# A change to a kernel

A Trainium2 kernel in raw Bass. Each change is traced through the code before it is run; then its result is given, and at the end why.

## The inputs

From the reference program:

~~~python
D_MODEL = 1024
BATCH = 1
SEQ = 1024
DEPTH = 1
DEC_BATCH = 8
DEC_SEQ = 8
PAST_LEN = 2048
PAGE_SIZE = 128
N_HEADS = 8
QK_NOPE = 64
QK_ROPE = 32
V_HEAD = 64
Q_LORA = 384
KV_LORA = 256
D_ATTN = N_HEADS * V_HEAD
D_CONV = D_MODEL // 2
CONV_WIDTH = 31
D_MIX = D_ATTN + D_CONV
D_IN = Q_LORA + KV_LORA + QK_ROPE + 2 * D_CONV
N_MEM = 256
X_HEADS = 4
X_HEAD_DIM = D_MODEL // X_HEADS
D_FF = 2816
FFN_CONV_WIDTH = 3
ROPE_THETA = 10000.0
EPS = 1e-6
Q_BLOCK = 128
NEG_INF = -1e30
ATTN_SCALE = (QK_NOPE + QK_ROPE) ** -0.5
X_SCALE = X_HEAD_DIM ** -0.5
kernel_name = 'hymba_mla_conformer_memxattn_convglu_step'
~~~

The reference program's inputs, by name, type and shape:

~~~text
x_prompt: float32 [1, 1024, 1024]
x_sample: float32 [8, 8, 1024]
cache_kv_latent: float32 [1, 160, 128, 256]
cache_k_rope: float32 [1, 160, 128, 32]
cache_mem_k: float32 [1, 8, 256, 4, 256]
cache_mem_v: float32 [1, 8, 256, 4, 256]
state_conv: float32 [1, 8, 30, 512]
state_ffn_conv: float32 [1, 8, 2, 2816]
page_table: int32 [8, 16]
mem_prompt: float32 [1, 256, 1024]
w_in: float32 [1, 1024, 1696]
g_q_a: float32 [1, 384]
w_q_b: float32 [1, 384, 768]
g_kv_a: float32 [1, 256]
w_uk: float32 [1, 256, 8, 64]
w_uv: float32 [1, 256, 8, 64]
w_dw: float32 [1, 31, 512]
b_dw: float32 [1, 512]
g_cln: float32 [1, 512]
b_cln: float32 [1, 512]
w_out: float32 [1, 1024, 1024]
g_mem: float32 [1, 1024]
w_xq: float32 [1, 1024, 1024]
w_xk: float32 [1, 1024, 1024]
w_xv: float32 [1, 1024, 1024]
w_xo: float32 [1, 1024, 1024]
w_up: float32 [1, 1024, 5632]
w_fdw: float32 [1, 3, 2816]
b_fdw: float32 [1, 2816]
w_down: float32 [1, 2816, 1024]
g_pre_mix: float32 [1, 1024]
g_post_mix: float32 [1, 1024]
g_pre_x: float32 [1, 1024]
g_post_x: float32 [1, 1024]
g_pre_ffn: float32 [1, 1024]
g_post_ffn: float32 [1, 1024]
~~~

## The kernel

This version passes the check below. Parts that the changes do not touch are left out, as marked.

~~~python
from contextlib import ExitStack
import concourse.bass as bass
from concourse import mybir
P = 128
F32 = mybir.dt.float32
F32R = mybir.dt.float32r
I32 = mybir.dt.int32
ALU = mybir.AluOpType
ACT = mybir.ActivationFunctionType
AX_X = mybir.AxisListType.X
D_MODEL, SEQ, DEC_B, DEC_S = 1024, 1024, 8, 8
PAST, PAGE = 2048, 128
HEADS, NOPE, ROPE, VH = 8, 64, 32, 64
Q_LORA, KV_LORA, D_CONV, CONV_W = 384, 256, 512, 31
XH, XD, N_MEM = 4, 256, 256
D_FF, FFN_W = 2816, 3
EPS = 1e-6
SAMPLE = DEC_B * DEC_S
T = SEQ + SAMPLE
KD = D_MODEL // P
KQ, KC, KU, KF = Q_LORA // P, KV_LORA // P, D_CONV // P, D_FF // P
PAGES = PAST // PAGE
PARTS = P // PAGES
PER_ROW = PAGE // PARTS
QT = SEQ // P
SCALE = float(NOPE + ROPE) ** -0.5
X_SCALE = float(XD) ** -0.5
CHUNKS = [(0, 512), (512, 512), (1024, SAMPLE)]
THIRD = 384
# ... lines 30 to 35 stand in the diff
             ("w_dw", KU * CONV_W), ("w_fdw", KF * FFN_W)]
VEC_AT, _n = {}, 0
for _name, _size in VEC_SIZES:
    VEC_AT[_name] = _n
    _n += _size
N_VEC = _n
def region(ps, s):
    return ps[:, 3 * s:3 * s + 3, :].rearrange("p a b -> p (a b)")[:, 0:T]
def thirds(ps, s):
    return lambda at, n: ps[:, 3 * s + at // THIRD, 0:n]
def pieces(ps, s):
    return [(ps[:, 3 * s:3 * s + 2, 0:THIRD], 0, 2 * THIRD, 2),
            (ps[:, 3 * s + 2:3 * s + 3, 0:T - 2 * THIRD], 2 * THIRD, T - 2 * THIRD, 1)]
def piece(ap, at, n, a):
    return ap[:, at:at + n].rearrange("p (a c) -> p a c", a=a)
def vec(K, name, j):
    a = VEC_AT[name] + j
    return K.vecs[:, a:a + 1]
# ... lines 54 to 58 left out
    def sem(what):
        made.append(ctx.enter_context(nc.semaphore(f"{stage}_{what}")))
        return made[-1]
    return sem
def norm_stage(nc, K, name, src, n_k, width, gain, dst, dim, add_to=None, center=False, bias=None, func=None,
               store=None, split=None, prefetch=False):
    chunks = CHUNKS if width == T else [(0, width)]
    with ExitStack() as ctx:
        sq = ctx.enter_context(nc.sbuf_tensor(f"{name}_sq", [P, 2, width], F32))
        acc = ctx.enter_context(nc.sbuf_tensor(f"{name}_acc", [P, width], F32))
        rstd = ctx.enter_context(nc.sbuf_tensor(f"{name}_rstd", [P, width], F32))
        if split is not None:
            whole = ctx.enter_context(nc.sbuf_tensor(f"{name}_whole", [P, 2, width], F32))
        sem = semaphores(nc, ctx, name)
        summed, mean_ready, centered = sem("summed"), sem("mean_ready"), sem("centered")
        squared, sq_added, total_ready, rooted = sem("squared"), sem("sq_added"), sem("total_ready"), sem("rooted")
        rstd_ready, scaled, done, stored = sem("rstd_ready"), sem("scaled"), sem("done"), sem("stored")
# ... lines 76 to 80 left out
        def _(act):
            if center:
                act.wait_ge(centered, n_k)
            for k in range(n_k):
                if k >= 2:
                    act.wait_ge(sq_added, k - 1)
                nc.scalar.activation(sq[:, k % 2, :], src[:, k, :], ACT.Square).then_inc(squared, 1)
# ... lines 88 to 110 left out
        def _(dve):
            if center:
                nc.vector.tensor_copy(acc[:, :], src[:, 0, :]).then_inc(summed, 1)
                for k in range(1, n_k):
                    dve.wait_ge(summed, k)
                    nc.vector.tensor_tensor(acc[:, :], acc[:, :], src[:, k, :], ALU.add).then_inc(summed, 1)
                dve.wait_ge(mean_ready, 1)
                for k in range(n_k):
                    nc.vector.scalar_tensor_tensor(src[:, k, :], mean_total, -1.0 / dim, src[:, k, :],
                                                   ALU.mult, ALU.add).then_inc(centered, 1)
            dve.wait_ge(squared, 1)
            nc.vector.tensor_copy(acc[:, :], sq[:, 0, :]).then_inc(sq_added, 1)
            for k in range(1, n_k):
                dve.wait_ge(squared, k + 1)
                dve.wait_ge(sq_added, k)
                nc.vector.tensor_tensor(acc[:, :], acc[:, :], sq[:, k % 2, :], ALU.add).then_inc(sq_added, 1)
            dve.wait_ge(rooted, 1)
            nc.vector.reciprocal(rstd[:, :], rstd[:, :]).then_inc(rstd_ready, 1)
            dve.wait_ge(rstd_ready, 1)
            def low_half(k):
                dve.wait_ge(hi_ready, k + 1)
                nc.vector.tensor_tensor(split[1][:, k, :], whole[:, k % 2, :], split[0][:, k, :].bitcast(F32),
                                        ALU.subtract).then_inc(done, 1)
            for k in range(n_k):
# ... lines 135 to 143 left out
                elif add_to is None:
                    nc.vector.scalar_tensor_tensor(dst[:, k, :], src[:, k, :], vec(K, gain, k), rstd[:, :],
                                                   ALU.mult, ALU.mult).then_inc(done if func is None else scaled, 1)
                else:
                    nc.vector.scalar_tensor_tensor(src[:, k, :], src[:, k, :], vec(K, gain, k), rstd[:, :],
                                                   ALU.mult, ALU.mult).then_inc(scaled, 1)
                    dve.wait_ge(scaled, k + 1)
                    nc.vector.tensor_tensor(dst[:, k, :], add_to[:, k, :], src[:, k, :], ALU.add).then_inc(done, 1)
        @block.sync
        def _(sp):
            if prefetch:
                load_units(sp, K, 1)
            if store is not None:
                sp.wait_ge(done, n_k)
                sp.wait_ge(stored, 16 * store(sp, stored))
        if prefetch:
            @block.gpsimd
            def _(pool):
# ... lines 162 to 173 stand in the diff
        for s in range(2):
            pool.wait_ge(K.unit_in[s], 16 * j + 16)
            pool.wait_ge(K.unit_used[s], j)
            pool.sem_inc(K.may_split, 1)
            nc.gpsimd.tensor_copy(K.w_hi[:, s, :], K.raw[:, s, :]).then_inc(K.hi_done[s], 1)
            pool.wait_ge(K.hi_done[s], j + 1)
            nc.gpsimd.tensor_tensor(K.w_lo[:, s, :], K.raw[:, s, :], K.w_hi[:, s, :].bitcast(F32), ALU.subtract
                                    ).then_inc(K.split_done[s], 1)
def feed(nc, K, block, pairs, last):
    n = pairs - 1 if last else pairs
    @block.sync
    def _(sp):
        load_units(sp, K, n)
    @block.gpsimd
    def _(pool):
        split_units(nc, pool, K, n)
    return n
def accumulate(nc, K, out, slot, hi, lo, first=True, last=True, tiles=range(KD), chunks=THIRDS):
    for k, tile in enumerate(tiles):
        w_hi, w_lo = (w[:, slot, tile * P:(tile + 1) * P] for w in (K.w_hi, K.w_lo))
        for p, (w, x) in enumerate(((w_hi, hi), (w_hi, lo), (w_lo, hi))):
            for at, n in chunks:
                mm = nc.tensor.matmul(out(at, n), w, x(k, at, n), start=first and k == 0 and p == 0,
                                      stop=last and k == len(tiles) - 1 and p == 2)
    return mm
def linear_stage(nc, K, name, dst, n_f, halves, src=None, last=True):
    n = n_f // 2
    hi, lo = halves
    with ExitStack() as ctx:
        sem = semaphores(nc, ctx, name)
        copied = [sem(f"copied{s}") for s in range(2)]
        hi_made, lo_made = sem("hi_made"), sem("lo_made")
        block = ctx.enter_context(nc.Block())
        fed = feed(nc, K, block, n, last)
        used, base = K.unit_used, K.pair
# ... lines 209 to 213 left out
        def _(pe):
            def unit(i, s):
                pe.wait_ge(copied[s], i)
                pe.wait_ge(K.split_done[s], i + (base + 1))
                accumulate(nc, K, thirds(K.ps, s), s, x_hi, x_lo).then_inc(used[s], 1)
            if src is not None:
                pe.wait_ge(K.split_done[0], base + 1)
                for k in range(KD):
                    pe.wait_ge(lo_made, k + 1)
# ... lines 223 to 234 left out
        def _(act):
# ... lines 236 to 238 left out
            with act.Fori(0, n) as i:
                act.wait_ge(used[0], i + (base + 1))
                for acc, at, n_at, a in pieces(K.ps, 0):
                    ins = nc.scalar.activation(dst[:, bass.ds(2 * i, 1), at:at + n_at].rearrange(
# ... lines 243 to 245 left out
        def _(dve):
# ... lines 247 to 251 left out
            with dve.Fori(0, n) as i:
                dve.wait_ge(used[1], i + (base + 1))
                for acc, at, n_at, a in pieces(K.ps, 1):
                    ins = nc.vector.tensor_copy(dst[:, bass.ds(2 * i + 1, 1), at:at + n_at].rearrange(
# ... lines 256 to 259 left out
def conv_taps(nc, K, dve, tapped, base, first, last):
    for t in range(first, last):
# ... lines 262 to 266 left out
        scale, done = vec(K, "w_dw", k * CONV_W + w), 2 * (t - base)
        if w == 0:
            bias = vec(K, "b_dw", k)
# ... lines 270 to 279 left out
def front_stage(nc, K, A, halves, gate, sq, x_rstd, q_rstd):
    hi, lo = halves
# ... lines 282 to 285 left out
    with ExitStack() as ctx:
        sem = semaphores(nc, ctx, "front")
# ... lines 288 to 290 left out
        hi_made, lo_made, squared, summed = (sem(w) for w in ("hi_made", "lo_made", "squared", "summed"))
        set_up, total_ready, rooted, rstd_ready = (sem(w) for w in ("set_up", "total_ready", "rooted", "rstd_ready"))
        scaled, normed, products, rotated, gated, gate_scaled, stored, tapped = (
            sem(w) for w in ("scaled", "normed", "products", "rotated", "gated", "gate_scaled", "stored", "tapped"))
        block = ctx.enter_context(nc.Block())
        used = K.unit_used
# ... lines 297 to 382 left out
        def _(act):
            def raw(n, u):
                act.wait_ge(used[u % 2], u // 2 + 1)
                for acc, at, w, a in pieces(K.ps, u % 2):
                    if u == PE_KEY:
                        ins = nc.scalar.activation(piece(K.kh[64:128, :], at, w, a), acc[64:128], ACT.Identity)
# ... lines 389 to 538 left out
    for to, rows in ((latents, K.A.cache_c), (ropes[:, :], K.A.cache_pe)):
# ... lines 540 to 542 left out
def prompt_attention_stage(nc, K):
    with ExitStack() as ctx:
        def sb(what, shape):
            return ctx.enter_context(nc.sbuf_tensor(f"mla_{what}", shape, F32))
        sem = semaphores(nc, ctx, "mla")
        TILES, BANK = HEADS * QT, 4
# ... lines 549 to 584 left out
        turn = K.ps[:, 4:6, :].rearrange("p a b -> p (a b)")
# ... lines 586 to 870 left out
def paged_attention_stage(nc, K):
    with ExitStack() as ctx:
        def sb(what, shape, dt=F32):
            return ctx.enter_context(nc.sbuf_tensor(f"paged_{what}", shape, dt))
        sem = semaphores(nc, ctx, "paged")
# ... lines 876 to 918 left out
        last = K.ps[:, 7, :]
# ... lines 920 to 1169 left out
def out_stage(nc, K, halves, rstd, mem_k, mem_v):
    hi, lo = halves
    with ExitStack() as ctx:
        def sb(what, shape, dt=F32):
            return ctx.enter_context(nc.sbuf_tensor(f"out_{what}", shape, dt))
        sem = semaphores(nc, ctx, "out")
# ... lines 1176 to 1180 left out
        mem_hi, mem_lo = (sb(f"mem_{x}", [P, KD, N_MEM], F32R) for x in ("hi", "lo"))
# ... lines 1182 to 1184 left out
        hi_made, lo_made, m_out, squared, summed, total_ready, rooted, rstd_ready = (
            sem(x) for x in ("hi_made", "lo_made", "m_out", "squared", "summed", "total_ready", "rooted", "rstd_ready"))
# ... lines 1187 to 1190 left out
        scaled, added, x_squared, x_hi_made, x_lo_made, x_total, x_rooted, x_rstd = (
            sem(x) for x in ("scaled", "added", "x_squared", "x_hi_made", "x_lo_made", "x_total", "x_rooted", "x_rstd"))
        kv_out, v_turned, v_out, stored = (sem(x) for x in ("kv_out", "v_turned", "v_out", "stored"))
        block = ctx.enter_context(nc.Block())
        used, base = K.unit_used, K.pair
# ... lines 1196 to 1296 left out
            def tile(k):
                act.wait_ge(added, k + 1)
                nc.scalar.activation(hi[:, k, :], K.x[:, k, :], ACT.Identity, scale=vec(K, "g_pre_x", k)
                                     ).then_inc(x_hi_made, 1)
                if k >= 2:
                    act.wait_ge(x_total, k - 1)
                nc.scalar.activation(sq[:, k % 2, :], K.x[:, k, :], ACT.Square).then_inc(x_squared, 1)
                if k + OLD < KD:
                    act.dma_start(old[:, k % OLD, :], K.A.x_t[:, k + OLD, :]).then_inc(old_in[k % OLD], 16)
# ... lines 1306 to 1343 left out
            def low_half(k):
                dve.wait_ge(x_hi_made, k + 1)
                nc.vector.scalar_tensor_tensor(lo[:, k, :], K.x[:, k, :], vec(K, "g_pre_x", k), hi[:, k, :].bitcast(F32),
                                               ALU.mult, ALU.subtract).then_inc(x_lo_made, 1)
# ... lines 1348 to 1400 left out
def prompt_cross_stage(nc, K, halves, rstd, mem_k, mem_v, xo, xq_sample):
    with ExitStack() as ctx:
        def sb(what, shape):
            return ctx.enter_context(nc.sbuf_tensor(f"xp_{what}", shape, F32))
        sem = semaphores(nc, ctx, "xp")
# ... lines 1406 to 1411 left out
        hi, lo = halves
        base, used = K.pair, K.unit_used
# ... lines 1414 to 1418 left out
        turn = K.ps[:, 5, :].rearrange("p (n c) -> p n c", n=2)
        fed = feed(nc, K, block, XH, True)
# ... lines 1421 to 1430 left out
            def project(h, s, first, last):
                if first == 0:
                    pe.wait_ge(q_odd_set if s == 0 else q_kept, h + s)
                    pe.wait_ge(K.split_done[s], h + (base + 1))
                mm = accumulate(nc, K, thirds(K.ps, 0), s, lambda k, at, n: hi[:, first + k, at:at + n],
                                lambda k, at, n: lo[:, first + k, at:at + n], first=first == 0, last=last == KD,
                                tiles=list(range(first, last)))
                if last == KD:
                    mm.then_inc(used[s], 1)
# ... lines 1440 to 1477 left out
        def _(act):
            def keep_q(h):
                act.wait_ge(used[0], h + (base + 1))
                act.wait_ge(q_set, h)
                for acc, at, n, a in pieces(K.ps, 0):
                    ins = nc.scalar.activation(piece(q_next, at, n, a), acc, ACT.Identity)
# ... lines 1484 to 1488 left out
            def exp(h, i):
                act.wait_ge(top_ready, h * QT + i + 1)
                act.wait_ge(turned, h * QT + max(i - 1, 0))
                nc.scalar.activation(prob[:, i % 2, :], score(i), ACT.Exp, bias=neg_top[:, i:i + 1],
                                     scale=X_SCALE, accum_out=den[:, i:i + 1]).then_inc(exped, 1)
# ... lines 1494 to 1513 left out
        def _(dve):
# ... lines 1515 to 1519 left out
            def set_q_odd(h):
                dve.wait_ge(used[1], h + (base + 1))
                for acc, at, n, a in pieces(K.ps, 0):
                    ins = nc.vector.tensor_tensor(piece(q[:, 1, :], at, n, a), acc, piece(rstd, at, n, a), ALU.mult)
# ... lines 1524 to 1560 left out
def sample_cross_stage(nc, K, xo, xq_sample):
    with ExitStack() as ctx:
        def sb(what, shape):
            return ctx.enter_context(nc.sbuf_tensor(f"xs_{what}", shape, F32))
        sem = semaphores(nc, ctx, "xs")
        R, SIDE = XH * DEC_S, 4
# ... lines 1567 to 1604 left out
        def _(pe):
# ... lines 1606 to 1615 left out
            def turn(g):
# ... lines 1617 to 1670 left out
        def _(dve):
            nc.vector.memset(qd[:, :, :, :], 0.0).then_inc(cleared, 1)
            for g in range(GROUPS):
# ... lines 1674 to 1679 left out
                nc.vector.reciprocal(inv[:, g:g + 1], den[:, g:g + 1]).then_inc(inv_ready, 1)
# ... lines 1681 to 1683 left out
                nc.vector.tensor_copy(prob_t[:, g, :, :].rearrange("p n r -> p (n r)"), K.ps[:, TURN_BANK, 0:2 * P]
                                      ).then_inc(turned_copied, 1)
                dve.wait_ge(feature_major, g + 1)
                for h in range(XH):
                    f = slice(2 * h, 2 * h + 2)
                    at = SEQ + g * SIDE * DEC_S
                    nc.vector.tensor_copy(
                        xo[:, f, at:at + SIDE * DEC_S].rearrange("p f (q s) -> p f q s", q=SIDE),
# ... lines 1692 to 1700 stand in the diff
        sem = semaphores(nc, ctx, "ffn")
        g_prompt = sb("g_prompt", [P, FPAD + SEQ])
        g_sample = sb("g_sample", [P, DEC_B, FPAD + DEC_S])
        hist = sb("hist", [P, KF, DEC_B, FPAD])
        last = sb("last", [P, KF, 1 + DEC_B, FPAD])
# ... lines 1706 to 1718 stand in the diff
            return i * 3 + (base - 1 + which)
# ... lines 1720 to 1729 stand in the diff
                for s in range(2):
                    pe.wait_ge(g_copied if s == 0 else multiplied, f * 4 if s == 0 else f)
                    pe.wait_ge(added, outs)
                    pe.wait_ge(K.split_done[s], j + 1)
                    accumulate(nc, K, thirds(K.ps, s), s, lambda k, at, n: hi[:, k, at:at + n],
                               lambda k, at, n: lo[:, k, at:at + n]).then_inc(used[s], 1)
            def down(f, j, outs):
                pe.wait_ge(hid_made, f)
                for t in range(KD):
                    if t < 2:
                        pe.wait_ge(g_copied if t == 0 else multiplied, f * 4 + 4 if t == 0 else f + 1)
                    else:
                        pe.wait_ge(added, outs + t - 1)
                    if t % DOWN_F == 0:
                        pe.wait_ge(K.split_done[t // DOWN_F], j + 1)
                    mm = accumulate(nc, K, thirds(K.ps, t % 2), t // DOWN_F, lambda k, at, n: hid_hi[:, k, at:at + n],
                                    lambda k, at, n: hid_lo[:, k, at:at + n],
                                    tiles=[2 * (t % DOWN_F), 2 * (t % DOWN_F) + 1])
# ... lines 1748 to 1779 stand in the diff
                                     ).then_inc(g_copied, 1)
                nc.scalar.activation(g_sample[:, :, FPAD:], K.ps[:, 2, SEQ % THIRD:T % THIRD].rearrange(
# ... lines 1782 to 1793 stand in the diff
            up(1, pair(0, 2))
            high_half(1, 1, 0)
            with act.Fori(1, STEPS) as i:
                up(2 * i, pair(i, 0))
# ... lines 1798 to 1810 stand in the diff
                                      g_sample[:, :, DEC_S:]).then_inc(kept, 1)
                for w in range(FFN_W):
                    scale = K.vecs[:, bass.ds(f * FFN_W + (VEC_AT["w_fdw"] + w), 1)]
                    in_p, in_s = g_prompt[:, w:w + SEQ], g_sample[:, :, w:w + DEC_S]
                    if w == 0:
                        dve.wait_ge(multiplied, f)
                        bias = K.vecs[:, bass.ds(f + VEC_AT["b_fdw"], 1)]
                        nc.vector.tensor_scalar(conv[:, 0:SEQ], in_p, scale, bias, ALU.mult, ALU.add
                                                ).then_inc(tap_done, 1)
                        nc.vector.tensor_scalar(conv_s, in_s, scale, bias, ALU.mult, ALU.add).then_inc(tap_done, 1)
                        continue
                    dve.wait_ge(tap_done, f * 6 + (2 * w - 1))
                    nc.vector.scalar_tensor_tensor(conv[:, 0:SEQ], in_p, scale, conv[:, 0:SEQ], ALU.mult, ALU.add
                                                   ).then_inc(tap_done, 1)
                    dve.wait_ge(tap_done, f * 6 + 2 * w)
# ... lines 1826 to 1831 stand in the diff
                    ins = nc.vector.tensor_tensor(piece(hid, at, n, a), acc, piece(conv, at, n, a), ALU.mult)
                ins.then_inc(multiplied, 1)
            def low_half(f, slot):
                dve.wait_ge(hid_hi_made, f + 1)
                nc.vector.tensor_tensor(hid_lo[:, slot, :], hid[:, :], hid_hi[:, slot, :].bitcast(F32), ALU.subtract
                                        ).then_inc(hid_made, 1)
            def add_down(outs):
                for t in range(KD):
                    dve.wait_ge(down_done, outs + t + 1)
                    for acc, at, n, a in pieces(K.ps, t % 2):
# ... lines 1842 to 1852 stand in the diff
                dve.wait_ge(added, i * KD - KD)
                up(2 * i, pair(i, 0))
                add_down(i * KD - KD)
# ... lines 1856 to 1865 stand in the diff
    with ExitStack() as top:
        def sb(stack, name, shape, dt=F32, side="left"):
            return stack.enter_context(nc.sbuf_tensor(name, shape, dt, side=side))
        K.ps = top.enter_context(nc.psum_tensor("ps", [P, 8, 512], F32))
        K.unit_in, K.hi_done, K.split_done, K.unit_used = (
            [top.enter_context(nc.semaphore(f"{x}{s}")) for s in range(2)]
            for x in ("unit_in", "hi_done", "split_done", "unit_used"))
        K.may_split, K.may_fetch = (top.enter_context(nc.semaphore(x)) for x in ("may_split", "may_fetch"))
        K.pair = K.fed = 0
        K.x = sb(top, "x", [P, KD, T])
        K.w_raw_in = top.enter_context(nc.semaphore("w_raw_in"))
        K.gathered = [top.enter_context(nc.semaphore(f"gathered{s}")) for s in range(2)]
        K.raw = sb(top, "raw", [P, 2, KD * P])
        K.w_hi, K.w_lo = (sb(top, n, [P, 2, KD * P], F32R) for n in ("w_hi", "w_lo"))
        K.vecs = sb(top, "vecs", [P, N_VEC])
        K.ident, K.ones, K.causal = (sb(top, n, [P, P]) for n in ("ident", "ones", "causal"))
        K.pages, K.part, K.page_rows = (sb(top, n, [P, DEC_B], I32) for n in ("pages", "part", "page_rows"))
        K.eps = sb(top, "eps", [P, 1])
        def halves_of_x(stack, name):
            return [sb(stack, f"{name}_{h}", [P, KD, T], F32R, "right") for h in ("hi", "lo")]
        with ExitStack() as mixer:
# ... lines 1887 to 1890 left out
            with ExitStack() as taps:
# ... lines 1892 to 1894 left out
                with ExitStack() as front:
                    h = halves_of_x(front, "h")
                    front_stage(nc, K, A, h, sb(front, "gate", [P, T]), sb(front, "sq", [P, 2, T]),
                                sb(front, "x_rstd", [P, T]), sb(front, "q_rstd", [P, T]))
# ... lines 1899 to 1903 left out
        with ExitStack() as cross:
            with ExitStack() as keys:
                mem_k = sb(keys, "mem_k", [P, KD, N_MEM], F32, "right")
                mem_v = sb(keys, "mem_v", [P, 2, D_MODEL], F32, "right")
                xq_sample = sb(keys, "xq_sample", [P, KD, SAMPLE], F32, "right")
                with ExitStack() as proj:
                    rstd = sb(proj, "rstd", [P, T], F32, "right")
                    h = halves_of_x(proj, "hx")
                    out_stage(nc, K, h, rstd, mem_k, mem_v)
# ... lines 1913 to 1931 stand in the diff
    "ffn_state_t": [P, KF, 1 + DEC_B, FPAD], "mem_k_t": [P, KD, N_MEM], "mem_v_t": [P, 2, D_MODEL],
}
def kernel(**inputs):
    import numpy as np
    import concourse.bacc as bacc
    from concourse.bass_utils import run_bass_kernel_spmd
    a = {k: np.asarray(v) for k, v in inputs.items()}
# ... lines 1939 to 1941 left out
    def tiles(m):
# ... lines 1943 to 1968 left out
    units = [tiles(np.concatenate([*glu[:KU - 1], wc, wpe, wpe, wpe, swapped(wpe), wq, glu[KU - 1]], axis=1)),
# ... lines 1970 to 1979 left out
    up = np.stack([tiles(gate), tiles(value)], axis=1)
# ... lines 1981 to 1994 left out
    A, arrays = Names(), {}
# ... lines 1996 to 1998 left out
        A.__dict__[name] = nc.dram_tensor(f"in_{name}", arr.shape, mybir.dt.from_np(arr.dtype),
                                          kind="ExternalInput").ap()
    for name, shape in OUTS.items():
        A.__dict__[name] = nc.dram_tensor(f"out_{name}", shape, F32, kind="ExternalOutput").ap()
# ... lines 2003 to 2008 left out
    ffn = r["ffn_state_t"].transpose(2, 3, 1, 0).reshape(1 + DEC_B, FPAD, D_FF)
# ... lines 2010 to 2018 left out
~~~

## The check

Each version is built for the chip and then run in the instruction-level simulator with its race detector on. The run must end, and the outputs must be finite and agree with the reference within bounds. A version can fail by a data race, a semaphore race, a deadlock, NaN or inf, wrong values, a read of memory that it has not written, or a refusal by the build. The simulator fills memory that was never written with NaN and refuses most reads of bytes that still belong to an earlier tile. The race detector takes semaphore waits and drains, with what follows from them, as order. Queue order serves between TensorE's matmuls and transposes, except in the row-tile case below; on another engine it does not order a compute instruction's write after an earlier compute instruction's read, whatever the distance. It also counts as data races, when nothing orders them, two engines on one PSUM bank and 32-partition quadrant, reads included; two matmuls from different row tiles of one tiling mode into one bank and quadrant; and two Pool instructions in which different Q7 cores both read or both write the same 16 partitions, the cores being counted from each operand's start partition. A wait on an engine's compute instruction covers its earlier compute instructions. Most reads of SBUF or PSUM bytes last written under another tensor's name are refused, padding included.

## Change 1, to the kernel above

~~~diff
--- before.py
+++ after.py
@@ -30,6 +30,7 @@
 THIRDS = [(0, THIRD), (THIRD, THIRD), (2 * THIRD, T - 2 * THIRD)]
 CPAD, FPAD = CONV_W - 1, FFN_W - 1
 DOWN_F = 4
+END = [(0, 448), (448, 448), (896, T - 896)]
 VEC_SIZES = [("g_pre_mix", KD), ("g_post_mix", KD), ("g_pre_x", KD), ("g_post_x", KD),
              ("g_pre_ffn", KD), ("g_post_ffn", KD), ("g_mem", KD), ("g_q_a", KQ), ("g_kv_a", KC),
              ("b_dw", KU), ("g_cln", KU), ("b_cln", KU), ("b_fdw", KF),
@@ -162,12 +163,12 @@
                 split_units(nc, pool, K, 1)
     if prefetch:
         K.fed += 1
-def load_units(sp, K, n):
-    with sp.Fori(K.fed, K.fed + n) as j:
+def load_units(sp, K, n, at=0, back=0):
+    with sp.Fori(K.fed + at, K.fed + at + n) as j:
         for s in range(2):
             sp.wait_ge(K.split_done[s], j)
             sp.sem_inc(K.may_fetch, 1)
-            sp.dma_start(K.raw[:, s, :], K.A.units[bass.ds(2 * j + s, 1)].rearrange("a p c -> p (a c)")
+            sp.dma_start(K.raw[:, s, :], K.A.units[bass.ds(2 * j + (s - back), 1)].rearrange("a p c -> p (a c)")
                          ).then_inc(K.unit_in[s], 16)
 def split_units(nc, pool, K, n):
     with pool.Fori(K.fed, K.fed + n) as j:
@@ -1692,9 +1693,13 @@
                         out_acc()[:, f, :].rearrange("p f (q r) -> p f q r", q=SIDE)[:, :, :, h * DEC_S:(h + 1) * DEC_S]
                     ).then_inc(out, 1)
     K.fed += 1
-def ffn_stage(nc, K, halves, y):
+def ffn_stage(nc, K, xo, halves):
     hi, lo = halves
+    xz = y = xo
     STEPS = KF // 2
+    SPLIT = 2 * THIRD
+    PASS_PAIRS = KD // 2
+    AB = [(0, SPLIT), (SPLIT, T - SPLIT)]
     with ExitStack() as ctx:
         def sb(what, shape, dt=F32):
             return ctx.enter_context(nc.sbuf_tensor(f"ffn_{what}", shape, dt))
@@ -1706,13 +1711,51 @@
         conv = sb("conv", [P, T])
         hid = sb("hid", [P, T])
         hid_hi, hid_lo = sb("hid_hi", [P, 2, T], F32R), sb("hid_lo", [P, 2, T], F32R)
+        rstd, pick = sb("rstd", [P, T]), sb("pick", [P, P])
+        sq2, sqb = sb("sq2", [P, 2, SPLIT]), sb("sqb", [P, T - SPLIT])
+        sqs = [hid[:, 0:SPLIT], g_prompt[:, FPAD:FPAD + SPLIT], sq2[:, 0, :], sq2[:, 1, :]]
+        sqbs = [sqb[:, :], last[:, :, :, :].rearrange("p a b w -> p (a b w)")[:, 0:T - SPLIT]]
+        z_sum = conv
+        hi_made, lo_made, z_out, z_squared, z_summed, z_total, z_rooted, z_rstd = (
+            sem(x) for x in ("hi_made", "lo_made", "z_out", "z_squared", "z_summed", "z_total", "z_rooted", "z_rstd"))
+        z_scaled, x_added, x_hi_made, x_lo_made, x_squared, x_summed, x_part, x_total, x_rooted, x_rstd = (
+            sem(x) for x in ("z_scaled", "x_added", "x_hi_made", "x_lo_made", "x_squared", "x_summed", "x_part",
+                             "x_total", "x_rooted", "x_rstd"))
+        picked, g_scaled, conv_scaled = sem("picked"), sem("g_scaled"), sem("conv_scaled")
         hist_in, padded, g_copied, tap_done, kept, acted, multiplied, stored = (
             sem(x) for x in ("hist_in", "padded", "g_copied", "tap_done", "kept", "acted", "multiplied", "stored"))
         hid_hi_made, hid_made, down_done, added = (sem(x) for x in ("hid_hi_made", "hid_made", "down_done", "added"))
+        end_done, end_added, end_squared, end_summed, end_rooted, end_rstd, end_scaled, end_out = (
+            sem(x) for x in ("end_done", "end_added", "end_squared", "end_summed", "end_rooted", "end_rstd",
+                             "end_scaled", "end_out"))
         block = ctx.enter_context(nc.Block())
         conv_s = conv[:, SEQ:T].rearrange("p (b s) -> p b s", b=DEC_B)
-        base, n_pairs = K.pair, 3 * STEPS
+        z_base, base, n_pairs = K.pair, K.pair + 2 * PASS_PAIRS, 3 * STEPS
         used = K.unit_used
+        end_r, END_BANKS = conv, 6
+        end_tiles = [(c, t, at, n) for c, (at, n) in enumerate(END) for t in range(KD)]
+        def z_unit(p, u):
+            return z_base + p * PASS_PAIRS + u // 2
+        def z_banks(p, u):
+            return slice(2 * (u % 2), 2 * (u % 2) + 2) if p == 0 else slice(3 * (u % 2) + 2, 3 * (u % 2) + 3)
+        def z_acc(p, u):
+            n = THIRD if p == 0 else T - SPLIT
+            return K.ps[:, z_banks(p, u), 0:n]
+        def token_tile(t, k, p):
+            at, n = AB[p]
+            return t[:, k, at:at + n].rearrange("p (a c) -> p a c", a=2 - p)
+        def z_total_at(p):
+            return K.ps[:, 6:8, 0:THIRD] if p == 0 else K.ps[:, 2:3, 0:T - SPLIT]
+        def x_sq(k, p):
+            if p == 0:
+                return sqs[k % 4]
+            return sqs[k % 4 // 2][:, k % 2 * THIRD:k % 2 * THIRD + T - SPLIT]
+        X_SUMS = [[(0, 512, 6, 0), (512, 256, 7, 0)], [(0, 192, 2, 320), (192, 128, 5, 320)]]
+        X_PART = [sqs[2], sqs[3]]
+        def end_sq(m, n):
+            return hid[:, (m % 2) * END[0][1]:(m % 2) * END[0][1] + n]
+        def end_total(c):
+            return K.ps[:, END_BANKS + c % 2, 0:END[c][1]]
         def pair(i, which):
             if isinstance(i, int) and i == 0:
                 return base + (0 if which == 0 else 1)
@@ -1720,10 +1763,14 @@
         @block.sync
         def _(sp):
             sp.dma_start(hist[:, :, :, :], K.A.state_ffn_t).then_inc(hist_in, 16)
-            load_units(sp, K, n_pairs - 1)
+            load_units(sp, K, PASS_PAIRS - 1)
+            load_units(sp, K, PASS_PAIRS + n_pairs, PASS_PAIRS - 1, KD)
             sp.wait_ge(kept, 2 * KF)
             sp.dma_start(K.A.ffn_state_t, last[:, :, :, :]).then_inc(stored, 16)
-            sp.wait_ge(stored, 16)
+            for c, (at, n) in enumerate(END):
+                sp.wait_ge(end_out, (c + 1) * KD)
+                sp.dma_start(K.A.y_t[:, :, at:at + n], K.x[:, :, at:at + n]).then_inc(stored, 16)
+            sp.wait_ge(stored, 16 + 16 * len(END))
         @block.tensor
         def _(pe):
             def up(f, j, outs):
@@ -1748,32 +1795,112 @@
                     mm.then_inc(down_done, 1)
                     if t % DOWN_F == DOWN_F - 1:
                         nc.tensor.drain().then_inc(used[t // DOWN_F], 1)
-            up(0, pair(0, 0), 0)
+            def project(p, u):
+                s = u % 2
+                pe.wait_ge(K.split_done[s], z_unit(p, u) + 1)
+                if u >= 2:
+                    pe.wait_ge(z_out, p * KD + u - 1)
+                for k in range(KD):
+                    if p == 0 and u == 0:
+                        pe.wait_ge(lo_made, k + 1)
+                    mm = accumulate(nc, K, lambda at, n: K.ps[:, z_banks(p, u).start + at // THIRD % 2, 0:n], s,
+                                    lambda _, at, n: hi[:, k, at:at + n], lambda _, at, n: lo[:, k, at:at + n],
+                                    first=k == 0, last=k == KD - 1, tiles=[k], chunks=THIRDS[0:2] if p == 0 else THIRDS[2:3])
+                mm.then_inc(used[s], 1)
+            def z_statistic(p):
+                at, n = AB[p]
+                pe.wait_ge(z_summed, p * (KD - 1) + KD - 1)
+                if p == 1:
+                    pe.wait_ge(z_out, 2 * KD)
+                for c in range(2 - p):
+                    w = n // (2 - p)
+                    mm = nc.tensor.matmul(z_total_at(p)[:, c, :], K.ones[:, :], z_sum[:, at + c * w:at + (c + 1) * w],
+                                          start=True, stop=True)
+                mm.then_inc(z_total, 1)
+            def sum_squares(p, turn):
+                pe.wait_ge(x_squared, p * KD + 4 * turn + 4)
+                for at, n, bank, col in X_SUMS[p]:
+                    for j in range(4):
+                        mm = nc.tensor.matmul(K.ps[32 * j:32 * j + 32, bank, col:col + n], K.ones[:, 0:32],
+                                              x_sq(4 * turn + j, p)[:, at:at + n], start=turn == 0, stop=turn == 1)
+                        if (at, n, bank, col) == X_SUMS[p][-1]:
+                            mm.then_inc(x_summed, 1)
+            def x_statistic(p):
+                pe.wait_ge(x_part, p + 1)
+                for at, n, bank, col in X_SUMS[p]:
+                    mm = nc.tensor.matmul(K.ps[:, bank, col:col + n], pick[:, :], X_PART[p][:, at:at + n],
+                                          start=True, stop=True)
+                mm.then_inc(x_total, 1)
+            def first_units(p, k):
+                pe.wait_ge(x_lo_made, p * KD + k + 1)
+                for s in range(2):
+                    mm = accumulate(nc, K, thirds(K.ps, s), s, lambda _, at, n: hi[:, k, at:at + n],
+                                    lambda _, at, n: lo[:, k, at:at + n], first=k == 0, last=k == KD - 1, tiles=[k],
+                                    chunks=THIRDS[0:2] if p == 0 else THIRDS[2:3])
+                    if p == 1 and k == KD - 1:
+                        mm.then_inc(used[s], 1)
+            for u in range(KD):
+                project(0, u)
+            project(1, 0)
+            z_statistic(0)
+            for u in range(1, KD - 1):
+                project(1, u)
+            pe.wait_ge(z_rooted, 1)
+            sum_squares(0, 0)
+            project(1, KD - 1)
+            for s in range(2):
+                pe.wait_ge(K.split_done[s], base + 1)
+            first_units(0, 0)
+            z_statistic(1)
+            for k in range(1, KD):
+                first_units(0, k)
+            sum_squares(0, 1)
+            pe.wait_ge(z_rooted, 2)
+            for k in range(KD):
+                first_units(1, k)
+                if k == 3:
+                    sum_squares(1, 0)
+                    pe.wait_ge(picked, 2)
+                    x_statistic(0)
+            sum_squares(1, 1)
+            x_statistic(1)
             up(1, pair(0, 2), 0)
             with pe.Fori(1, STEPS) as i:
                 up(2 * i, pair(i, 0), i * KD - KD)
                 down(2 * i, pair(i, 1), i * KD - KD)
                 up(2 * i + 1, pair(i, 2), i * KD)
             pe.wait_ge(hid_made, KF)
-            for t in range(KD):
-                if t < 2:
-                    pe.wait_ge(g_copied if t == 0 else multiplied, 4 * KF if t == 0 else KF)
-                else:
-                    pe.wait_ge(added, (STEPS - 1) * KD + t - 1)
-                if t % DOWN_F == 0:
-                    pe.wait_ge(K.split_done[t // DOWN_F], base + n_pairs)
-                accumulate(nc, K, thirds(K.ps, t % 2), t // DOWN_F, lambda k, at, n: hid_hi[:, k, at:at + n],
-                           lambda k, at, n: hid_lo[:, k, at:at + n],
-                           tiles=[2 * (t % DOWN_F), 2 * (t % DOWN_F) + 1]).then_inc(down_done, 1)
-            pe.wait_ge(down_done, STEPS * KD)
+            def end_sum(m):
+                c, t, at, n = end_tiles[m]
+                pe.wait_ge(end_squared, m + 1)
+                if t == 0 and c >= 2:
+                    pe.wait_ge(end_rooted, c - 1)
+                nc.tensor.matmul(end_total(c), K.ones[:, :], end_sq(m, n), start=t == 0, stop=t == KD - 1
+                                 ).then_inc(end_summed, 1)
+            pe.wait_ge(added, (STEPS - 1) * KD)
+            for s in range(2):
+                pe.wait_ge(K.split_done[s], base + n_pairs)
+            for m, (c, t, at, n) in enumerate(end_tiles):
+                if m >= END_BANKS:
+                    pe.wait_ge(end_added, m - END_BANKS + 1)
+                accumulate(nc, K, lambda _, n: K.ps[:, m % END_BANKS, 0:n], t // DOWN_F,
+                           lambda k, at, n: hid_hi[:, k, at:at + n], lambda k, at, n: hid_lo[:, k, at:at + n],
+                           tiles=[2 * (t % DOWN_F), 2 * (t % DOWN_F) + 1], chunks=[(at, n)]).then_inc(end_done, 1)
+                if m >= 2:
+                    end_sum(m - 2)
+            pe.wait_ge(end_done, len(end_tiles))
             for s in range(2):
                 pe.sem_inc(used[s], 1)
+            end_sum(len(end_tiles) - 2)
+            end_sum(len(end_tiles) - 1)
         @block.scalar
         def _(act):
             def up(f, j):
                 act.wait_ge(used[0], j + 1)
                 act.wait_ge(tap_done, f * 6)
                 act.wait_ge(kept, f * 2)
+                if isinstance(f, int) and f == 0:
+                    act.wait_ge(x_summed, 16)
                 nc.scalar.activation(piece(g_prompt, FPAD, 2 * THIRD, 2), K.ps[:, 0:2, 0:THIRD], ACT.Identity
                                      ).then_inc(g_copied, 1)
                 nc.scalar.activation(g_prompt[:, FPAD + 2 * THIRD:], K.ps[:, 2, 0:SEQ % THIRD], ACT.Identity
@@ -1782,12 +1909,73 @@
                     "p (b s) -> p b s", b=DEC_B), ACT.Identity).then_inc(g_copied, 1)
                 nc.scalar.activation(g_sample[:, :, 0:FPAD], hist[:, bass.ds(f, 1), :, :].rearrange(
                     "p a b w -> p (a b) w"), ACT.Identity).then_inc(g_copied, 1)
+                if isinstance(f, int) and f == 0:
+                    x_root(1)
                 act.wait_ge(tap_done, f * 6 + 6)
                 nc.scalar.activation(conv[:, :], conv[:, :], ACT.Silu).then_inc(acted, 1)
             def high_half(f, slot, downs):
                 act.wait_ge(multiplied, f + 1)
                 act.wait_ge(down_done, downs)
                 nc.scalar.activation(hid_hi[:, slot, :], hid[:, :], ACT.Identity).then_inc(hid_hi_made, 1)
+            def keep_z(p, u):
+                s = u % 2
+                act.wait_ge(used[s], z_unit(p, u) + 1)
+                nc.scalar.activation(token_tile(xz, u, p), z_acc(p, u), ACT.Identity).then_inc(z_out, 1)
+                act.wait_ge(z_out, p * KD + u + 1)
+                at, n = AB[p]
+                if u >= 3:
+                    act.wait_ge(z_summed, p * (KD - 1) + u - 2)
+                to = (sqs if p == 0 else sqbs)[u % 2]
+                nc.scalar.activation(z_sum[:, at:at + n] if u == 0 else to, xz[:, u, at:at + n], ACT.Square
+                                     ).then_inc(z_squared, 1)
+            def z_root(p):
+                act.wait_ge(z_total, p + 1)
+                at, n = AB[p]
+                nc.scalar.activation(z_sum[:, at:at + n].rearrange("p (a c) -> p a c", a=2 - p), z_total_at(p), ACT.Sqrt,
+                                     bias=K.eps[:, :], scale=1.0 / D_MODEL).then_inc(z_rooted, 1)
+            def tile(p, k):
+                at, n = AB[p]
+                act.wait_ge(x_added, p * KD + k + 1)
+                act.wait_ge(used[1], z_unit(p, KD - 1) + 1)
+                nc.scalar.activation(hi[:, k, at:at + n], K.x[:, k, at:at + n], ACT.Identity, scale=vec(K, "g_pre_ffn", k)
+                                     ).then_inc(x_hi_made, 1)
+                if k >= 4 or p == 1:
+                    act.wait_ge(x_summed, 8 * p + 4 * (k // 4))
+                nc.scalar.activation(x_sq(k, p), K.x[:, k, at:at + n], ACT.Square).then_inc(x_squared, 1)
+            def keep_sums(p):
+                act.wait_ge(x_summed, 8 * p + 8)
+                for at, n, bank, col in X_SUMS[p]:
+                    ins = nc.scalar.activation(X_PART[p][:, at:at + n], K.ps[:, bank, col:col + n], ACT.Identity)
+                ins.then_inc(x_part, 1)
+            def x_root(p):
+                act.wait_ge(x_total, p + 1)
+                for at, n, bank, col in X_SUMS[p]:
+                    ins = nc.scalar.activation(rstd[:, AB[p][0] + at:AB[p][0] + at + n], K.ps[:, bank, col:col + n],
+                                               ACT.Sqrt, bias=K.eps[:, :], scale=1.0 / D_MODEL)
+                ins.then_inc(x_rooted, 1)
+            for k in range(KD):
+                nc.scalar.activation(hi[:, k, :], xo[:, k, :], ACT.Identity).then_inc(hi_made, 1)
+            act.wait_ge(lo_made, KD)
+            for u in range(KD):
+                keep_z(0, u)
+            keep_z(1, 0)
+            z_root(0)
+            keep_z(1, 1)
+            for k in range(KD - 2):
+                tile(0, k)
+                keep_z(1, k + 2)
+            tile(0, KD - 2)
+            tile(0, KD - 1)
+            z_root(1)
+            for k in range(4):
+                tile(1, k)
+            keep_sums(0)
+            tile(1, 4)
+            tile(1, 5)
+            x_root(0)
+            tile(1, 6)
+            tile(1, 7)
+            keep_sums(1)
             act.wait_ge(hist_in, 16)
             up(0, pair(0, 0))
             high_half(0, 0, 0)
@@ -1798,13 +1986,35 @@
                 high_half(2 * i, 0, i * KD)
                 up(2 * i + 1, pair(i, 2))
                 high_half(2 * i + 1, 1, i * KD)
+            def end_square(m):
+                c, t, at, n = end_tiles[m]
+                act.wait_ge(end_added, m + 1)
+                if m >= 2:
+                    act.wait_ge(end_summed, m - 1)
+                nc.scalar.activation(end_sq(m, n), y[:, t, at:at + n], ACT.Square).then_inc(end_squared, 1)
+            def end_root(c):
+                at, n = END[c]
+                act.wait_ge(end_summed, (c + 1) * KD)
+                nc.scalar.activation(end_r[:, at:at + n], end_total(c), ACT.Sqrt, bias=K.eps[:, :], scale=1.0 / D_MODEL
+                                     ).then_inc(end_rooted, 1)
+            act.wait_ge(hid_made, KF)
+            for m, (c, t, at, n) in enumerate(end_tiles):
+                end_square(m)
+                if t == 1 and c >= 1:
+                    end_root(c - 1)
+            end_root(len(END) - 1)
         @block.gpsimd
         def _(pool):
-            split_units(nc, pool, K, n_pairs - 1)
+            split_units(nc, pool, K, 2 * PASS_PAIRS - 1 + n_pairs)
         @block.vector
         def _(dve):
             def up(f, j):
                 dve.wait_ge(g_copied, f * 4 + 4)
+                g_p, g_s = g_prompt[:, FPAD:], g_sample[:, :, FPAD:]
+                nc.vector.tensor_tensor(g_p, g_p, rstd[:, 0:SEQ], ALU.mult).then_inc(g_scaled, 1)
+                nc.vector.tensor_tensor(g_s, g_s, rstd[:, SEQ:T].rearrange("p (b s) -> p b s", b=DEC_B), ALU.mult
+                                        ).then_inc(g_scaled, 1)
+                dve.wait_ge(g_scaled, f * 2 + 2)
                 nc.vector.tensor_copy(last[:, bass.ds(f, 1), 0, :].rearrange("p a w -> p (a w)"),
                                       g_prompt[:, SEQ:]).then_inc(kept, 1)
                 nc.vector.tensor_copy(last[:, bass.ds(f, 1), 1:, :].rearrange("p a b w -> p (a b) w"),
@@ -1826,6 +2036,8 @@
                     nc.vector.scalar_tensor_tensor(conv_s, in_s, scale, conv_s, ALU.mult, ALU.add
                                                    ).then_inc(tap_done, 1)
                 dve.wait_ge(acted, f + 1)
+                nc.vector.tensor_tensor(conv[:, :], conv[:, :], rstd[:, :], ALU.mult).then_inc(conv_scaled, 1)
+                dve.wait_ge(conv_scaled, f + 1)
                 dve.wait_ge(used[1], j + 1)
                 dve.wait_ge(hid_made, f)
                 for acc, at, n, a in pieces(K.ps, 1):
@@ -1842,11 +2054,69 @@
                         y_at = piece(y[:, t, :], at, n, a)
                         ins = nc.vector.tensor_tensor(y_at, acc, y_at, ALU.add)
                     ins.then_inc(added, 1)
+            def add_z_square(p, u):
+                at, n = AB[p]
+                dve.wait_ge(z_squared, p * KD + u + 1)
+                if u >= 2:
+                    dve.wait_ge(z_summed, p * (KD - 1) + u - 1)
+                nc.vector.tensor_tensor(z_sum[:, at:at + n], z_sum[:, at:at + n], (sqs if p == 0 else sqbs)[u % 2],
+                                        ALU.add).then_inc(z_summed, 1)
+            def z_reciprocal(p):
+                at, n = AB[p]
+                dve.wait_ge(z_rooted, p + 1)
+                nc.vector.reciprocal(z_sum[:, at:at + n], z_sum[:, at:at + n]).then_inc(z_rstd, 1)
+                dve.wait_ge(z_rstd, p + 1)
+            def new_x(p, k):
+                at, n = AB[p]
+                z_at, x_at = xz[:, k, at:at + n], K.x[:, k, at:at + n]
+                dve.wait_ge(z_squared, p * KD + k + 1)
+                nc.vector.scalar_tensor_tensor(z_at, z_at, vec(K, "g_post_x", k), z_sum[:, at:at + n], ALU.mult, ALU.mult
+                                               ).then_inc(z_scaled, 1)
+                dve.wait_ge(z_scaled, p * KD + k + 1)
+                nc.vector.tensor_tensor(x_at, x_at, z_at, ALU.add).then_inc(x_added, 1)
+            def x_low(p, k):
+                at, n = AB[p]
+                dve.wait_ge(x_hi_made, p * KD + k + 1)
+                nc.vector.scalar_tensor_tensor(lo[:, k, at:at + n], K.x[:, k, at:at + n], vec(K, "g_pre_ffn", k),
+                                               hi[:, k, at:at + n].bitcast(F32), ALU.mult, ALU.subtract
+                                               ).then_inc(x_lo_made, 1)
+            def x_reciprocal(p):
+                at, n = AB[p]
+                dve.wait_ge(x_rooted, p + 1)
+                nc.vector.reciprocal(rstd[:, at:at + n], rstd[:, at:at + n]).then_inc(x_rstd, 1)
             nc.vector.memset(g_prompt[:, 0:FPAD], 0.0).then_inc(padded, 1)
+            nc.vector.memset(pick[:, :], 0.0).then_inc(picked, 1)
+            dve.wait_ge(picked, 1)
+            for j in range(4):
+                ins = nc.vector.memset(pick[32 * j:32 * j + 1, :], 1.0)
+            ins.then_inc(picked, 1)
+            for k in range(KD):
+                dve.wait_ge(hi_made, k + 1)
+                nc.vector.tensor_tensor(lo[:, k, :], xo[:, k, :], hi[:, k, :].bitcast(F32), ALU.subtract
+                                        ).then_inc(lo_made, 1)
+            for u in range(1, KD):
+                add_z_square(0, u)
+            z_reciprocal(0)
+            for k in range(KD):
+                new_x(0, k)
+                if k >= 1:
+                    x_low(0, k - 1)
+                    add_z_square(1, k)
+            x_low(0, KD - 1)
+            z_reciprocal(1)
+            for k in range(KD):
+                new_x(1, k)
+                if k >= 1:
+                    x_low(1, k - 1)
+            x_low(1, KD - 1)
+            for p in range(2):
+                x_reciprocal(p)
+            dve.wait_ge(x_rstd, 2)
+            dve.wait_ge(padded, 1)
+            up(0, pair(0, 0))
+            low_half(0, 0)
             nc.vector.memset(y[:, :, :], 0.0).then_inc(padded, 1)
             dve.wait_ge(padded, 2)
-            up(0, pair(0, 0))
-            low_half(0, 0)
             up(1, pair(0, 2))
             low_half(1, 1)
             with dve.Fori(1, STEPS) as i:
@@ -1856,10 +2126,37 @@
                 low_half(2 * i, 0)
                 up(2 * i + 1, pair(i, 2))
                 low_half(2 * i + 1, 1)
+            def end_add(m):
+                c, t, at, n = end_tiles[m]
+                dve.wait_ge(end_done, m + 1)
+                y_at = y[:, t, at:at + n]
+                nc.vector.tensor_tensor(y_at, K.ps[:, m % END_BANKS, 0:n], y_at, ALU.add).then_inc(end_added, 1)
+            def end_reciprocal(c):
+                at, n = END[c]
+                dve.wait_ge(end_rooted, c + 1)
+                nc.vector.reciprocal(end_r[:, at:at + n], end_r[:, at:at + n]).then_inc(end_rstd, 1)
+                dve.wait_ge(end_rstd, c + 1)
+            def end_finish(m):
+                c, t, at, n = end_tiles[m]
+                y_at, x_at = y[:, t, at:at + n], K.x[:, t, at:at + n]
+                dve.wait_ge(end_squared, m + 1)
+                nc.vector.scalar_tensor_tensor(y_at, y_at, vec(K, "g_post_ffn", t), end_r[:, at:at + n], ALU.mult, ALU.mult
+                                               ).then_inc(end_scaled, 1)
+                dve.wait_ge(end_scaled, m + 1)
+                nc.vector.tensor_tensor(x_at, x_at, y_at, ALU.add).then_inc(end_out, 1)
             dve.wait_ge(added, (STEPS - 1) * KD)
-            add_down((STEPS - 1) * KD)
-    K.pair += n_pairs
-    K.fed += n_pairs - 1
+            FINISH_AFTER = {4: [0], 5: [1, 2], 6: [3, 4], 7: [5, 6, 7]}
+            for m, (c, t, at, n) in enumerate(end_tiles):
+                end_add(m)
+                if c >= 1 and t == 3:
+                    end_reciprocal(c - 1)
+                for k in FINISH_AFTER.get(t, []) if c >= 1 else []:
+                    end_finish((c - 1) * KD + k)
+            end_reciprocal(len(END) - 1)
+            for k in range(KD):
+                end_finish((len(END) - 1) * KD + k)
+    K.pair += 2 * PASS_PAIRS + n_pairs
+    K.fed += 2 * PASS_PAIRS - 1 + n_pairs
 def build(nc, A):
     K = Names()
     K.A = A
@@ -1913,19 +2210,7 @@
                     xo = sb(cross, "xo", [P, KD, T])
                     prompt_cross_stage(nc, K, h, rstd, mem_k, mem_v, xo, xq_sample)
                 sample_cross_stage(nc, K, xo, xq_sample)
-            xz = sb(cross, "xz", [P, KD, T])
-            with ExitStack() as proj:
-                linear_stage(nc, K, "xo", xz, KD, halves_of_x(proj, "xo"), src=xo)
-            norm_stage(nc, K, "post_x", xz, KD, T, "g_post_x", K.x, D_MODEL, add_to=K.x)
-        with ExitStack() as ffn:
-            h = halves_of_x(ffn, "hf")
-            norm_stage(nc, K, "pre_ffn", K.x, KD, T, "g_pre_ffn", None, D_MODEL, split=h, prefetch=True)
-            y = sb(ffn, "y", [P, KD, T])
-            ffn_stage(nc, K, h, y)
-            def store_y(sp, stored):
-                sp.dma_start(A.y_t, K.x[:, :, :]).then_inc(stored, 16)
-                return 1
-            norm_stage(nc, K, "post_ffn", y, KD, T, "g_post_ffn", K.x, D_MODEL, add_to=K.x, store=store_y)
+            ffn_stage(nc, K, xo, halves_of_x(cross, "xo"))
 OUTS = {
     "y_t": [P, KD, T], "kv_latent_t": [P, KC, T], "k_rope_t": [ROPE, T],
     "conv_prompt_t": [KU, P, CPAD], "conv_sample_t": [KU, P, DEC_B, CPAD],
~~~

### Trace

1. Hunks in order.
- `END` adds token chunks 448, 448, 192.
- `load_units` gains `at` and `back`; it touches `K.raw`, `unit_in`, `split_done` and the unit index.
- `ffn_stage` takes `xo`, aliases `xz = y = xo`, and adds `rstd`, `pick`, `sq2`, `sqb`, views on `hid`, `g_prompt`, `last` and `conv`, plus many semaphores.
- The helpers map z to banks 0-3 (pass 0) or banks 2 and 5 (pass 1), the totals to 6, 7 and 2, and the x sums to 6, 7 and then 2, 5 from column 320.
- Sync reloads the projection weights and stores y in three parts.
- PE gets two projection passes, statistics, interleaved first units and a new tail over banks 0-5 with totals in 6 and 7.
- ACT gets the keeps, squares, roots, `x_root(1)` inside `up(0)`, and the tail squares.
- Pool's unit count changes. DVE gets the reductions, the new x, the rstd multiplies and the tail.
- `build` drops `linear_stage` and three `norm_stage` calls.

2. Space, in bytes per partition, each buffer rounded to 32. `x` 34816, `raw` 8192, `w_hi` and `w_lo` 16384, `vecs` 285 words 1152, three [P,P] 1536, indices 96, `eps` 32: 62208. `xo` 34816 and the halves 69632 give 166656. `g_prompt` 4128, `g_sample` 320, `hist` 1408, `last` 1600, `conv` and `hid` 8704, `hid_hi` and `hid_lo` 17408 give 200224. `rstd` 4352, `pick` 512, `sq2` 6144, `sqb` 1280 give 212512. The Trainium skill's SBUF page leaves about 208 KiB. It fits by about 300 on the printed names; this is tight but no refusal follows.

3. Unit counting. Sync loads `PASS_PAIRS - 1` = 3 pairs, then 4 + n_pairs pairs with `at=3, back=8`. Pool splits `2 * PASS_PAIRS - 1 + n_pairs` = 7 + n_pairs, equal to 3 + 4 + n_pairs. One pair was prefetched by `sample_cross_stage` (`K.fed += 1`), so pass 0 uses that pair and the first three loads. From z pair 4 onward the index is 2j + s - 8, which repeats the eight projection tiles and then continues with the ffn units. `K.fed` and `K.pair` advance by 7 + n_pairs and 8 + n_pairs. The feeding agrees.

4. Pass 0, first trips. `project(0, 0)` waits `split_done[0]` at z_base + 1 and `lo_made` k + 1, and writes banks 0 and 1. `project(0, 1)` gives `z_banks` slice(2, 4), banks 2 and 3. `project(0, 2)` waits `z_out` 1, so `keep_z(0, 0)` has read banks 0 and 1. `project(0, 7)` waits `z_out` 6, so `keep_z(0, 5)` has read banks 2 and 3. Inside the pass every reuse of a bank pair is ordered by `pe.wait_ge(z_out, p * KD + u - 1)`.

5. Does the same wait cover the turn from pass 0 to pass 1? PE runs `project(0, 7)` and next `project(1, 0)`. For p = 1, u = 0 the banks are `slice(3 * (u % 2) + 2, 3 * (u % 2) + 3)` = slice(2, 3). With at = 768, `at // THIRD % 2` is 0, so the matmuls write bank 2, columns 0 to 319, on 128 partitions, with `start=k == 0`. The wait stands under `if u >= 2`, which is false.

The only wait met is `pe.wait_ge(K.split_done[s], z_unit(p, u) + 1)`, i.e. slot 0 at z_base + 5. Pool's split of that pair waits on `unit_in[0]` and on `unit_used[0]` at z_base + 4, which `project(0, 6)` increments. The DMA waits on `split_done[0]`. None of these passes through ACT's handling of unit 7. The `lo_made` wait is only for p = 0, u = 0.

On the other side, `keep_z(0, 7)` waits `used[1]` at z_base + 4, incremented at the end of `project(0, 7)`, and then reads `z_acc(0, 7)` = `K.ps[:, 2:4, 0:384]`. That read includes bank 2, columns 0 to 319. `z_out` 8 follows it, but PE first asks for `z_out` 9 in `project(1, 2)`. The read and the new write share bank, quadrants and even bytes, with no order between them. PE may start about when ACT starts reading; the PSUM page also calls such an overlap a collision. A definite race.

6. Further into pass 1. `project(1, 1)` uses bank 5, untouched in pass 0, and u from 2 on has its wait. `z_statistic(0)` writes banks 6 and 7 after `z_summed` 7. `z_statistic(1)` writes bank 2 after `z_out` 16, so all pass-1 keeps are over. `sum_squares(0, 0)` writes 6 and 7 after `z_rooted` 1. These three are ordered.

7. `first_units(0, 0)` writes banks 0, 1, 3 and 4 after `x_lo_made` 1, which follows `x_added` and the complete `z_summed` of pass 0; ACT's pass-0 reads have ended by then.

8. Is the sharing of banks 2 and 5 in `X_SUMS[1]` sound? `first_units(1, k)` keeps a group open for k = 0 to 7 in bank 2 (slot 0) and bank 5 (slot 1), columns 0 to 319. After k = 3, `sum_squares(1, 0)` issues matmuls with `start=turn == 0`, true, at columns 320 and up of those banks, over all four quadrants. The PSUM page says that such a start clears the written-bits of the whole 2 KiB bank on the quadrants written. So `first_units(1, 4)`, with start false, overwrites the sums of k = 0 to 3. Tokens 768 to 1087 of feature tile 0 lose half their contraction, for gate and value. On a chip these are wrong values, seen also in `ffn_state_t`.

9. `x_root(1)` stands in ACT's `up(0)` after the fourth `g_copied` increment and reads banks 2 and 5. PE's `up(1)` slot 0 waits only `g_copied` 4, `added` 0 and a split, then writes banks 0, 1 and 2. The read of bank 2 is not ordered before that write: a second bank conflict, with disjoint columns. Slot 1 waits `multiplied` 1, which lies behind `x_rstd` 2 and so behind `x_rooted` 2; bank 5 is safe.

10. Is there a cycle before step 5's place? DVE makes `lo` from `hi_made`; ACT waits `lo_made` 8 and then keeps z; PE needs `lo_made` k + 1. `add_z_square(0, u)` needs `z_squared` u + 1, and `keep_z` with u at least 3 needs `z_summed` u - 2, given by the addition of unit u - 2. PE arrives at `project(1, 0)` without a hang.

11. Tail, briefly. Tile m from 6 on waits `end_added` m - 5, which frees bank m % 6. `end_sum(m - 2)` waits `end_squared` m - 1. Totals for chunk 2 in bank 6 wait `end_rooted` 1. `end_sq` is 448 wide at offset 0 or 448, inside `hid`. The PE waits are consistent. The memset of `y` follows DVE's own chain through `x_added`, and ACT's squares of `xz` are behind `z_squared` waits.

12. Weighing. Three faults stand: the unordered write of bank 2 at the pass turn (step 5), the written-bits cleared in banks 2 and 5 (step 8) and the late read of bank 2 (step 9). The first does not depend on a schedule, is earliest in the program and is what a race detector reports before any output is compared. The forecast is a data race on PSUM bank 2 between `project(1, 0)` and `keep_z(0, 7)`.

Verdict before the run: it fails with a data race (chance of passing: 3 in 100).

### Result

The version failed with a data race.

~~~text
PsumBankConflict: PSUM bank conflict (core 0): Activation READ(ps) and the earlier PE WRITE(ps) both use PSUM bank 2, partitions 0-31, and nothing orders them: the earlier instruction is PE instruction #4839 and engine Activation is only synchronized with PE instructions through #4833.
Prior Instruction I-9061 :  PE Matmult out=[dt.float32@ps_set+1024:[[4096, 128], [1, 320]]] in=[dt.float32r@xo_hi_set+1856:[[8704, 128], [1, 320]], dt.float32r@w_lo_set+128:[[2048, 128], [1, 128]]] start_tensor_calc=False stop_tensor_calc=False tile_size=(128, 128) tile_position=(0, 0) 
Current Instruction I-10384 : ACT Activation wait:S[unit_used1]>=27 out=[dt.float32@xo_set+7616:[[8704, 128], [1, 768]]] in=[dt.float32@ps_set+1024:[[4096, 128], [512, 2], [1, 384]], 0, 1, 0] func=ActivationFunctionType.Identity  update:S[ffn_z_out]++1
~~~

## Trying a fix

Step 5: PE #4839 is `project(1, 0)` in bank 2; ACT's `keep_z(0, 7)` knows PE only through #4833. The turn needs `z_out` 8. Step 8 needs no second start; step 9, like `x_statistic(1)` against `up(0)`'s copies, needs `x_root(1)` before those copies.

~~~diff
--- before.py
+++ after.py
@@ -1801,4 +1801,6 @@
                 if u >= 2:
                     pe.wait_ge(z_out, p * KD + u - 1)
+                elif p == 1 and u == 0:
+                    pe.wait_ge(z_out, KD)
                 for k in range(KD):
                     if p == 0 and u == 0:
@@ -1823,5 +1825,5 @@
                     for j in range(4):
                         mm = nc.tensor.matmul(K.ps[32 * j:32 * j + 32, bank, col:col + n], K.ones[:, 0:32],
-                                              x_sq(4 * turn + j, p)[:, at:at + n], start=turn == 0, stop=turn == 1)
+                                              x_sq(4 * turn + j, p)[:, at:at + n], start=p == 0 and turn == 0, stop=turn == 1)
                         if (at, n, bank, col) == X_SUMS[p][-1]:
                             mm.then_inc(x_summed, 1)
@@ -1901,5 +1903,5 @@
                 act.wait_ge(kept, f * 2)
                 if isinstance(f, int) and f == 0:
-                    act.wait_ge(x_summed, 16)
+                    x_root(1)
                 nc.scalar.activation(piece(g_prompt, FPAD, 2 * THIRD, 2), K.ps[:, 0:2, 0:THIRD], ACT.Identity
                                      ).then_inc(g_copied, 1)
@@ -1910,6 +1912,4 @@
                 nc.scalar.activation(g_sample[:, :, 0:FPAD], hist[:, bass.ds(f, 1), :, :].rearrange(
                     "p a b w -> p (a b) w"), ACT.Identity).then_inc(g_copied, 1)
-                if isinstance(f, int) and f == 0:
-                    x_root(1)
                 act.wait_ge(tap_done, f * 6 + 6)
                 nc.scalar.activation(conv[:, :], conv[:, :], ACT.Silu).then_inc(acted, 1)
~~~

Pass 0 gives exactly eight `z_out` increments, so the new wait ends without needing pass 1. `first_units(1, 0)` clears banks 2 and 5; the sums then overwrite columns from 320. `x_root(1)` waits `x_total` 2, which follows all sixteen `x_summed`, and `g_copied` 4 now covers its read. `keep_sums(1)` precedes it, so no cycle appears. The remaining risk is a hidden fault in the long tail or in left-out lines. Chance of passing: 82 in 100.

The patched version stopped with an error in the simulator.

~~~text
RuntimeError: I-9464: start=False matmul into ps outside an open accumulation group in that PSUM bank (none started, already stopped, or the data belongs to another group): missing start=True?
~~~

### A second try, on top of the first

The first fault is gone, since the run now gets past `project(1, 0)`, but the patch for step 8 fell short. The message refuses a `start=False` matmul in a bank where its group was never started. The likely one, by the new flag, is `sum_squares(1, 0)` at column 320 of bank 2: cleared bits let it overwrite, yet the only open group there is that of `first_units(1, k)`, over columns 0 to 319. The sums need a start of their own in banks without an open group. After `first_units(0, 7)` banks 0, 1, 3 and 4 hold closed groups in columns 0 to 383, so columns 384 to 511 are free. The 320 tokens fit as 128, 128 and 64. A start there clears only bits, and the closed data stay. `turn == 0` can start them again.

~~~diff
--- before.py
+++ after.py
@@ -1751,5 +1751,5 @@
                 return sqs[k % 4]
             return sqs[k % 4 // 2][:, k % 2 * THIRD:k % 2 * THIRD + T - SPLIT]
-        X_SUMS = [[(0, 512, 6, 0), (512, 256, 7, 0)], [(0, 192, 2, 320), (192, 128, 5, 320)]]
+        X_SUMS = [[(0, 512, 6, 0), (512, 256, 7, 0)], [(0, 128, 0, 384), (128, 128, 1, 384), (256, 64, 3, 384)]]
         X_PART = [sqs[2], sqs[3]]
         def end_sq(m, n):
@@ -1825,5 +1825,5 @@
                     for j in range(4):
                         mm = nc.tensor.matmul(K.ps[32 * j:32 * j + 32, bank, col:col + n], K.ones[:, 0:32],
-                                              x_sq(4 * turn + j, p)[:, at:at + n], start=p == 0 and turn == 0, stop=turn == 1)
+                                              x_sq(4 * turn + j, p)[:, at:at + n], start=turn == 0, stop=turn == 1)
                         if (at, n, bank, col) == X_SUMS[p][-1]:
                             mm.then_inc(x_summed, 1)
~~~

Between the two turns PE writes only banks 2, 5, 6 and 7, so each sum keeps its bits. ACT reads banks 0, 1 and 3 in `keep_sums(1)` and `x_root(1)` while PE stays out of them; `g_copied` 4 and `multiplied` 1 guard their reuse. Three chunks still raise `x_summed` four times per turn, on the last chunk. No memory is added. The unrun tail remains the main risk, and a start beside unread closed data is the smaller one. Chance of passing: 85 in 100.

The patched version passed the check.

The patched version passed the check; it was not run on a chip. The run confirms the set of edits, not each alone. The wait for `z_out` 8 cures the bank 2 race: PE no longer starts `project(1, 0)` while ACT copies unit 7. `z_banks`, with disjoint banks for the turn, is another place. The first try's "step 8 needs no second start" fell: the simulator refused its `start=False`. The second try named `sum_squares(1, 0)` as the likely matmul, but the numbers speak against it. Counted on from I-9061 in the first message, with one number for each wait and one for the wait that the first try added, `sum_squares(1, 0)` has I-9423 to I-9430, and I-9464 is the first matmul of `sum_squares(1, 1)`. By then `first_units(1, 7)` has stopped the group in bank 2, which fits the message's "already stopped". The second patch gives both turns a group of their own in other banks.

## Why change 1 failed

The deciding rule, in the check and in the Trainium skill's PSUM page, is that two engines on one bank and quadrant need an order; on a chip a collision gives an error and wrong read data. Before the change, `linear_stage` had `pe.wait_ge(copied[s], i)` before each reuse. The second message adds that in this kernel the simulator takes `start=False` only inside an open group.

The trace in hindsight. The forecast was right, and step 5 decided it: it holds. Recounted, the 212512 bytes, the 3 + 4 + n_pairs loads and the semaphore values hold too.

Steps 8 and 9 name further faults that the first run stopped too early to show. Both follow from the printed code, though neither was run alone, and the patched version has neither. Whether step 8's would show as wrong values or be refused by the simulator's group rule was not shown.

Beside step 9 the trace missed one: `x_part` 2 lets `x_statistic(1)` write bank 2 while ACT's `up(0)`, which waits only for `x_summed` 16, reads that bank (not run alone). In the patched version `x_root(1)` stands before those copies. Step 2's tight space is settled, since the patched version was built and ran.

To carry over. When a PE loop is run as two passes with different PSUM bank maps, check the first units of the second pass against the last reads of the first. A reuse wait guarded by `if u >= 2` leaves out the first two units of each pass.
